# A change to a kernel

A Trainium2 kernel in raw Bass. Each change is traced through the code before it is run; then its result is given, and at the end why.

## The inputs

From the reference program:

~~~python
D_MODEL = 1024
BATCH = 1
SEQ = 256
DEPTH = 2
N_A_LAYERS = DEPTH // 2
N_B_LAYERS = DEPTH - N_A_LAYERS
QB = 128
DA_HEAD_DIM = 64
DA_HEADS = D_MODEL // (2 * DA_HEAD_DIM)
DA_QK = DA_HEADS * 2 * DA_HEAD_DIM
DA_V = DA_HEADS * 2 * DA_HEAD_DIM
DA_IN = 2 * DA_QK + DA_V + DA_V
LAMBDA_INIT = tuple(0.8 - 0.6 * math.exp(-0.3 * l) for l in range(N_A_LAYERS))
SB_HEAD_DIM = 64
SB_HEADS = D_MODEL // SB_HEAD_DIM
SB_W = SB_HEADS * SB_HEAD_DIM
SB_IN = SB_W + SB_W
ROPE_THETA = 500000.0
ROT_DIM = DA_HEAD_DIM // 4
RMS_EPS = 1e-6
N_AB_LAYERS = (DEPTH + 1) // 2
N_C_LAYERS = DEPTH // 2
M_HEADS = 4
M_QK_DIM = 64
M_V_DIM = 128
M_CHUNK = 64
GATE_SOFTCAP = 15.0
G_HEADS = 4
G_K_DIM = 128
G_V_DIM = 128
G_CHUNK = 64
SHORT_CONV = 4
C_HEADS = 8
C_K_DIM = D_MODEL // C_HEADS
C_V_DIM = D_MODEL // C_HEADS
C_CHUNK = 32
D_FF = 2816
FFN_CONV = 3
EPS = 1e-6
M_QK = M_HEADS * M_QK_DIM
M_V = M_HEADS * M_V_DIM
G_QK = G_HEADS * G_K_DIM
G_V = G_HEADS * G_V_DIM
def setup_inputs(seed=0):
    out = dict(first_inputs(seed))
    for name, value in second_inputs(seed + 1).items():
        if name != "x":
            out[name + "_2"] = value
    return out
def setup_inputs(seed=0):
    import zlib
    import numpy as np
    out = dict(_drawn_inputs(seed))
    spreads = {}
    factors = {'a_q_norm': 3.567,
     'a_k_norm': 3.083,
     'a_lk2': 8.0,
     'a_subln': 2.781,
     'kv_norm': 4.094,
     'b_norm': 3.904,
     'norm_gains_2': 3.275,
     'ab_m_norm_2': 8.0,
     'ab_g_a_log_2': 8.0,
     'ab_g_dt_bias_2': 3.098,
     'ab_g_norm_2': 8.0,
     'c_lb_logits_2': 8.0,
     'c_norm_2': 8.0,
     'ffn_conv_b_2': 8.0}
    for name, (base, spread) in spreads.items():
        noise = np.random.default_rng([zlib.crc32(name.encode()), seed]).standard_normal(out[name].shape)
        drawn = base * np.exp(spread * noise) if base else spread * noise
        out[name] = __import__('jax').numpy.asarray(drawn.astype(out[name].dtype))
    for name, factor in factors.items():
        out[name] = (out[name] * factor).astype(out[name].dtype)
    return out
~~~

## The kernel

This version passes the check below. Parts that the changes do not touch are left out, as marked.

~~~python
import itertools
import math
import numpy as np
import concourse.bass as bass
from concourse import mybir
F32 = mybir.dt.float32
F32R = mybir.dt.float32r
I32 = mybir.dt.int32
ALU = mybir.AluOpType
ACT = mybir.ActivationFunctionType
AX = mybir.AxisListType
P = 128
D = 1024
S = 256
ST = S // P
KT = D // P
NC = 512
# ... lines 18 to 36 left out
    at = 0
# ... lines 38 to 49 left out
def _const():
    at = 0
    for name, n in [("causal_neg", P), ("cos", ST * ROT // 2), ("sin", ST * ROT // 2), ("upper", P),
                    ("after", P), ("sb_neg", P), ("neg_ones", P), ("ones", P), ("sb_mask", 3 * P), ("sb_bias", 3 * P),
                    ("levels", HB * (len(LEVELS) - 1)), ("ident64", HB), ("select", 4 * P), ("near", 16 * FAR), ("near_ident", NEAR)]:
        CONST[name] = (at, n)
        at += n
    return at
N_CONST = _const()
FIRST_CONST = CONST["upper"][0]
N_FIRST = P + KT
def constant_table():
    t = np.zeros((P, N_CONST), np.float32)
    r, c = np.arange(P)[:, None], np.arange(P)[None, :]
    def put(name, value):
        at, n = CONST[name]
        t[:, at:at + n] = value
    put("upper", r <= c)
    put("after", r > c)
    put("sb_neg", -(r >= c).astype(np.float32))
    put("neg_ones", -1.0)
    put("ones", 1.0)
    put("causal_neg", np.where(c <= r, 0.0, NEG))
    strict = (r < c).astype(np.float32)
    full = np.ones((P, P), np.float32)
    put("sb_mask", np.concatenate([strict, full, strict], 1))
    put("sb_bias", np.where(np.concatenate([strict, full, strict], 1) > 0, 0.0, NEG))
    rb, cb = r % HB, np.arange(HB)[None, :]
    put("levels", np.concatenate([(rb // (2 * n) == cb // (2 * n)) & (rb // n % 2 == 0) & (cb // n % 2 == 1)
                                  for n in LEVELS[:-1]], 1))
    put("ident64", rb == cb)
    half = ROT // 2
    inv = np.power(np.float32(ROPE_THETA), -np.arange(half, dtype=np.float32) / np.float32(half))
    ang = np.arange(S, dtype=np.float32)[:, None] * inv.astype(np.float32)[None, :]
    for name, f in (("cos", np.cos), ("sin", np.sin)):
# ... lines 85 to 91 stand in the diff
    put("near_ident", near == np.arange(NEAR)[None, :])
    return t
PAR = {}
def _par():
    at = 0
    for name, n in [("qk_gain", 2 * DA_DIM), ("lam_in", 4 * DA_DIM), ("gate_bias", 16), ("a_log", 4), ("qk_col", 2)]:
        PAR[name] = (at, n)
        at += n
    return at
N_PAR = _par()
FFN_LAG = 4
HIDDEN = FFN_LAG + 2
def small_parameters(a):
    cols, par = np.zeros((P, 6 * P), np.float32), np.zeros((P, N_PAR), np.float32)
    def put(name, value):
        v = value.reshape(-1, P)
        cols[:, ROW[name]:ROW[name] + v.shape[0]] = v.T
    put("a_norm", a["a_norm"][0])
    put("kv_norm", a["kv_norm"])
    put("b_norm", a["b_norm"][0])
    put("subln", a["a_subln"][0])
    for l in range(2):
        put(f"n{l}0", a["norm_gains_2"][l, 0])
        put(f"n{l}2", a["norm_gains_2"][l, 2])
    put("m_norm", a["ab_m_norm_2"][0])
    put("g_norm", a["ab_g_norm_2"][0])
    put("c_norm", a["c_norm_2"][0])
    put("lb", a["c_lb_logits_2"])
# ... lines 120 to 190 left out
        self.queue, self.done, self.value = queue, nc.alloc_semaphore(f"{name}_done"), {}
# ... lines 192 to 194 left out
    def mark(self, *step):
        self.count += 1
        if step:
            self.value[step] = self.count
        return 1
    def also(self, *step):
        self.value[step] = self.count
    def wait_ge(self, other, *step):
        value = other.value.get(step, 1)
        if self.met.get(other.done.name, 0) < value:
            self.met[other.done.name] = value
            self.q.wait_ge(other.done, value)
def build(nc, a, out):
# ... lines 208 to 240 left out
    psum = nc.alloc_psum_tensor("psum", [P, 8, NC], F32)
    def c_(name, lo=0, hi=None):
        at, n = CONST[name]
        return const[:, at + lo:at + (n if hi is None else hi)]
# ... lines 245 to 268 left out
    def blk(j):
        return slice((j % 2) * P, (j % 2 + 1) * P)
    ident = first[:, 0:P]
# ... lines 272 to 288 left out
    def dve_lo():
# ... lines 290 to 294 left out
        dve.q.tensor_tensor(w_lo[i % SPLIT][:, :], raw[i % RAW][:, :], w_hi[i % SPLIT][:, :].bitcast(F32),
                            ALU.subtract).then_inc(dve.done, dve.mark("lo", i))
# ... lines 297 to 301 left out
    def mm(o, lhs, rhs, start=True, stop=True, loose=False):
        kw = {"skip_group_check": True} if loose else {}
        return pe.q.matmul(o, lhs, rhs, start=start, stop=stop, **kw)
# ... lines 305 to 309 left out
    def tr(o, src, n=P):
        return pe.q.transpose(o, src, ident[0:n, 0:n])
    def pe_idle(n):
        for _ in range(n):
            mm(psum[:, 0, 0:P], ident, ident)
# ... lines 315 to 320 left out
    def pe_quarter(name, c, i, kind, src_t, u, pair, free=(), free1=(), first=False, between=None):
# ... lines 322 to 329 left out
        for b in range(2):
# ... lines 331 to 335 left out
            for kk in range(PK):
                k = i * PK + kk
                if kind == "tokens":
                    last = mm3(psum[:, banks[b], :], [v[:, k, b * P:(b + 1) * P] for v in src_t],
                               (hi[:, kk, :], lo[:, kk, :]), k == 0, k == KT - 1)
                else:
                    if first:
                        pe.wait_ge(dve, u, "lo", i, kk)
                    for f in (2 * b, 2 * b + 1):
                        fs = slice(f * P, (f + 1) * P)
# ... lines 346 to 356 left out
    def token_products(n, i, t, src_t, bank):
        hi, lo = (view(w[n % SPLIT], 0, PK, NC) for w in (w_hi, w_lo))
        for kk in range(PK):
            k = i * PK + kk
            last = mm3(psum[:, bank, :], [v[:, k, t * P:(t + 1) * P] for v in src_t], (hi[:, kk, :], lo[:, kk, :]),
# ... lines 362 to 373 left out
    def act_token_half(name, c, dst, pair, norm=None):
# ... lines 375 to 379 left out
        act.q.activation(dst[:, 0], psum[:, 2 * pair, :], ACT.Copy, scale=scale).then_inc(
            act.done, act.mark("ev", name, c))
    def dve_token_half(name, c, dst, pair, norm=None):
        dve.wait_ge(pe, "half1", name, c)
        if norm:
            dve.wait_ge(act, "rstd", norm, 1)
            dve.q.tensor_scalar(dst[:, 1], psum[:, 2 * pair + 1, :], norm_rstd[norm][1], None, ALU.mult).then_inc(
                dve.done, dve.mark("ev", name, c))
        else:
            dve.q.tensor_copy(dst[:, 1], psum[:, 2 * pair + 1, :]).then_inc(dve.done, dve.mark("ev", name, c))
    def act_feature_half(name, c, dst, pair, scale=1.0):
        act.wait_ge(pe, "half0", name, c)
        act.q.activation(dst[:, 0:2, :], psum[:, 2 * pair, :].rearrange("p (f t) -> p f t", f=2), ACT.Copy,
                         scale=scale).then_inc(act.done, act.mark("ev", name, c))
    def dve_feature_half(name, c, dst, pair, scale=1.0):
        dve.wait_ge(pe, "half1", name, c)
        dve.q.tensor_scalar(dst[:, 2:4, :], psum[:, 2 * pair + 1, :].rearrange("p (f t) -> p f t", f=2), scale, None,
# ... lines 397 to 400 left out
    def act_rstd(sums, n, dst, *step, eps=eps1):
        act.wait_ge(pool, "eps")
        act.q.activation(dst, sums, ACT.Ln, scale=1.0 / n, bias=eps).then_inc(act.done, act.mark("ln", *step))
        act.wait_ge(act, "ln", *step)
        act.q.activation(dst, dst, ACT.Exp, scale=-0.5).then_inc(act.done, act.mark("rstd", *step))
# ... lines 406 to 408 left out
        sums, rstd = norm_sums[name], norm_rstd[name]
# ... lines 410 to 421 left out
    def dve_rms_diag(name):
        for t in range(ST):
            dve.wait_ge(act, "rstd", name, t)
            last = dve.q.tensor_scalar(rms_diag[:, t, :], ident, norm_rstd[name][t], None, ALU.mult)
        last.then_inc(dve.done, dve.mark("rms_diag", name))
    def pe_rms_row(name, bank, *free):
# ... lines 428 to 430 left out
        for t in range(ST):
            last = mm(psum[:, bank, t * P:(t + 1) * P], c_("ones"), rms_diag[:, t, :])
        last.then_inc(pe.done, pe.mark("rms_row", name))
    def dve_rms_row(name, bank):
        dve.wait_ge(pe, "rms_row", name)
        dve.q.tensor_copy(rms_row, psum[:, bank, 0:S]).then_inc(dve.done, dve.mark("rms_row", name))
    def dve_feature_rms(name, c, dst, pair, scale, norm):
        dve.wait_ge(dve, "rms_row", norm)
        for b in range(2):
            dve.wait_ge(pe, f"half{b}", name, c)
            dve.q.scalar_tensor_tensor(dst[:, 2 * b:2 * b + 2, :],
                                       psum[:, 2 * pair + b, :].rearrange("p (f t) -> p f t", f=2), scale,
                                       rms_row.unsqueeze(1).broadcast_to([P, 2, S]), ALU.mult, ALU.mult).then_inc(
                dve.done, dve.mark(EV[b], name, c))
    def pe_feature(name, src, kk, ready, bank=None):
        b = 4 + kk if bank is None else bank
        for step in ready:
            pe.wait_ge(*step)
        for j in range(2):
            for t in range(ST):
                last = tr(psum[:, b, (j * ST + t) * P:(j * ST + t + 1) * P],
# ... lines 452 to 455 left out
    def act_first_features(name, dst, gain):
        act.wait_ge(pe, "turned", name, 0)
        for k in range(2):
            act.q.activation(dst[0][:, k, :], x_turned(k), ACT.Copy, scale=gain(k)).then_inc(
                act.done, act.mark("hi", name, 0, k))
    def dve_first_features(name, dst, gain):
        for k in range(2):
            dve.wait_ge(act, "hi", name, 0, k)
            dve.q.scalar_tensor_tensor(dst[1][:, k, :], x_turned(k), gain(k), dst[0][:, k, :].bitcast(F32), ALU.mult,
                                       ALU.subtract).then_inc(dve.done, dve.mark(name, "lo", 0, k))
        dve.also(name, "lo", 0)
    def act_feature(name, kk, dsts, turned=None, bank=None):
        b = 4 + kk if bank is None else bank
# ... lines 469 to 474 left out
    def dve_feature(name, kk, dsts, bank=None):
        b = 4 + kk if bank is None else bank
        dve.wait_ge(act, "hi", name, kk)
        for (hi, lo), gain in dsts:
            for j in range(2):
                k, x = 2 * kk + j, psum[:, b, j * S:(j + 1) * S]
                if gain:
                    last = dve.q.scalar_tensor_tensor(lo[:, k, :], x, gain(k), hi[:, k, :].bitcast(F32), ALU.mult,
                                                      ALU.subtract)
                else:
                    last = dve.q.tensor_tensor(lo[:, k, :], x, hi[:, k, :].bitcast(F32), ALU.subtract)
# ... lines 486 to 507 left out
    def dve_head_norm(name, dst, o, gates, heads, sq, ready):
        sums, rstd = head_sums[name], head_rstd[name]
        for step in ready:
            dve.wait_ge(*step)
        for t in range(ST):
            dve.q.tensor_tensor(dst[:, t], o[:, t], gates[:, t], ALU.mult).then_inc(dve.done, dve.mark("gated", name, t))
        for t in range(ST):
            dve.wait_ge(act, "square", name, t)
            dve.q.tensor_reduce(sums[:, t, :], sq[:, t], AX.X, ALU.add).then_inc(dve.done, dve.mark("sums", name, t))
        dve.wait_ge(act, "rstd", name)
        for t in range(ST):
            dve.wait_ge(dve, "gated", name, t)
            dve.q.tensor_tensor(dst[:, t], dst[:, t], rstd[:, t, :].unsqueeze(2).broadcast_to([P, heads, P]),
                                ALU.mult).then_inc(dve.done, dve.mark("heads", name, t))
    def dve_add(name, c):
        for t in range(ST):
            dst = x_res[:, t, c * NC:(c + 1) * NC]
            dve.wait_ge(pe, f"half{t}", name, c)
            dve.q.tensor_tensor(dst, psum[:, 2 * c + t, :], dst, ALU.add).then_inc(
# ... lines 527 to 530 left out
    def pool_post_gain(layer, which, *ready):
        for step in ready:
            pool.wait_ge(*step)
        gain = a["norm_gains_2"][layer, which, :].rearrange("(a n) -> a n", a=1).broadcast_to([P, D])
# ... lines 535 to 568 left out
    def act_first_hi(half):
        act.q.wait_ge(arrived[0] if half else in_half, 16)
        cs = slice(half * NC, (half + 1) * NC)
        act.q.activation(w_hi[0][:, cs], raw[0][:, cs], ACT.Copy).then_inc(act.done, act.mark("first_hi", half))
        if half:
            act.also("hi", 0)
    def dve_first_lo(half):
        dve.wait_ge(act, "first_hi", half)
        cs = slice(half * NC, (half + 1) * NC)
        dve.q.tensor_tensor(w_lo[0][:, cs], raw[0][:, cs], w_hi[0][:, cs].bitcast(F32), ALU.subtract).then_inc(
# ... lines 579 to 622 left out
    def sp_x(kk):
        cs = slice(kk * S, (kk + 1) * S)
        sp.q.dma_start(x_res[:, :, cs], a["x"][0].rearrange("(t p) d -> p t d", p=P)[:, :, cs]).then_inc(in_x[kk], 16)
# ... lines 626 to 674 left out
    tile_cols = [slice(0, P), slice(P, 3 * P)]
# ... lines 676 to 681 left out
        at = 4 * A_COLS[c]
# ... lines 683 to 688 left out
    def pe_a_quarter(n):
        c = 3 + n // 4
        pe_quarter("A", c, n % 4, "tokens", u_t, "na", 0, *by_bank(a_evicted(c - 1)))
# ... lines 692 to 713 left out
    def pe_a_turn(c):
# ... lines 715 to 721 left out
        for t in range(ST):
            for j in range(4):
                last = tr(psum[:, b + t, j * P:(j + 1) * P], a_chunk(c)[:, t, j * P:(j + 1) * P])
# ... lines 725 to 749 left out
    def dve_a_rope(c):
        x = a_groups(c)
        if c % 2:
            dve.wait_ge(act, "rstd", "A.qk", c)
            dve.q.tensor_tensor(x, x, qk_rstd[:, c].unsqueeze(3).broadcast_to([P, ST, 8, DA_DIM]), ALU.mult).then_inc(
# ... lines 755 to 758 left out
        for i, part in enumerate((t1, t2, t1, t2)):
            last = dve.q.tensor_tensor(parts[:, i], part, turns[:, c % 2, i].unsqueeze(2).broadcast_to([P, ST, 8, 8]),
# ... lines 761 to 763 left out
        dve.q.tensor_tensor(t1, parts[:, 0], parts[:, 1], ALU.subtract)
        dve.q.tensor_tensor(t2, parts[:, 2], parts[:, 3], ALU.add).then_inc(dve.done, dve.mark("A.rope", c))
    def pe_a_scores(h):
# ... lines 767 to 773 left out
        rows = [slice(64 * c, 64 * c + 64) for c in range(2)]
        for c, r in enumerate(rows):
            mm(sc[:, c, 0:P], qt[r, h, 0:P], kt[r, h, 0:P], True, False, True)
        for c, r in enumerate(rows):
# ... lines 778 to 781 left out
    def pe_a_mixed(h):
# ... lines 783 to 790 left out
        for j in range(3):
            last = tr(bt[:, j * P:(j + 1) * P], mixed[h % 2][:, j * P:(j + 1) * P])
        last.then_inc(pe.done, pe.mark("A.mix_turned", h))
    def pe_a_values(h):
        z, vh = h % 2, slice(h * P, (h + 1) * P)
# ... lines 796 to 849 left out
    def dve_a_out(h):
        dve.wait_ge(pe, "A.value", h)
        dve.q.tensor_tensor(ao_tok[:, :, h * P:(h + 1) * P], bo[:, 0:S].rearrange("p (t n) -> p t n", t=ST),
                            inv[:, h, :, 0].unsqueeze(2).broadcast_to([P, ST, P]), ALU.mult).then_inc(
            dve.done, dve.mark("A.out", h))
    def pair_cols(e):
        return slice(e * S, (e + 1) * S)
# ... lines 857 to 874 left out
    def dve_a_pair_norm(e):
# ... lines 876 to 878 left out
        dve.q.tensor_tensor(y, y, ao_rstd[:, e].unsqueeze(3).broadcast_to([P, ST, 2, P]), ALU.mult).then_inc(
# ... lines 880 to 886 left out
    def pe_a_out(n):
        c, i = A_FIRST[n]
        free = [[(act, "A.mixT", DA_HEADS - 1), (dve, "A.out", DA_HEADS - 1)]] if c else by_bank(a_evicted(7))
        pe_quarter("Ao", c, i, "tokens", u2_t, "ya", c, *free)
    def pe_a():
        pe_a_first()
        for i in range(1, 4):
            pe_quarter("A", 0, i, "tokens", u_t, "na", 0, A_BEFORE[0], between=pe_a_turns if i == 1 else None)
        pe_chunk("A", 1, "tokens", u_t, "na", a_pair(1), A_BEFORE[1])
        for i in range(4):
            pe_quarter("A", 2, i, "tokens", u_t, "na", 0, *by_bank(A_BEFORE[2]))
# ... lines 898 to 931 left out
    def act_a():
# ... lines 933 to 939 left out
        act.q.activation(ident_r[:, :], ident, ACT.Copy)
        act.q.activation(causal_r[:, 0:P], c_("causal_neg"), ACT.Copy)
        act.q.activation(causal_r[:, P:2 * P], ident, ACT.Copy, scale=0.0)
        act.q.activation(causal_r[:, 2 * P:], c_("causal_neg"), ACT.Copy).then_inc(act.done, act.mark("A.causal"))
# ... lines 944 to 1011 left out
    def dve_a_lambda():
        dve.wait_ge(act, "A.lam_e")
        dve.q.tensor_tensor(neg_lam, lam_e[:, 1:2], lam_e[:, 0:1], ALU.subtract).then_inc(
            dve.done, dve.mark("A.neg_lam"))
        dve.wait_ge(dve, "A.neg_lam")
        dve.q.tensor_scalar(neg_lam, neg_lam, LAMBDA_INIT, None, ALU.subtract).then_inc(dve.done, dve.mark("A.lam"))
    def dve_a_parameters():
        dve.q.wait_ge(in_gain, 32)
        for at in (0, 64):
            last = dve.q.memset(qk_col[at:at + ROT, :], 1.0)
        last.then_inc(dve.done, dve.mark("A.qk_col"))
        for i, (name, half) in enumerate((("cos", 0), ("sin", 1), ("sin", 0), ("cos", 1))):
            last = dve.q.tensor_tensor(
                turns[:, :, i], c_(name).rearrange("p (t d) -> p t d", t=ST).unsqueeze(1).broadcast_to([P, 2, ST, 8]),
                qk_gain[:, :, 8 * half:8 * half + 8].unsqueeze(2).broadcast_to([P, 2, ST, 8]), ALU.mult)
# ... lines 1027 to 1138 left out
    def pe_b_quarter(n):
        if n < 16:
            c = 4 + n // 4
            pe_quarter("B", c, n % 4, "tokens" if c < 6 else "features", u_t if c < 6 else u2_t, "nb" if c < 6 else "nb2", 0,
# ... lines 1143 to 1158 left out
    def pe_b_scores(hp):
# ... lines 1160 to 1163 left out
        rows = [slice(64 * c, 64 * c + 64) for c in range(2)]
        for c, r in enumerate(rows):
            mm(zz[:, c, 0:S], kt[r, hp, 0:P], qt[r, hp, :], True, False, True)
        for c, r in enumerate(rows):
            mm(zz[:, c, S:384], kt[r, hp, P:S], qt[r, hp, P:S], False, False, True)
        for c in range(2):
            last = mm(zz[:, c, :].rearrange("p (j n) -> p j n", n=P)[:, 0:3:2, :], ident_r[:, :],
                      sb_bias_r[:, :].unsqueeze(1).broadcast_to([P, 2, P]), False, True, True)
# ... lines 1172 to 1181 left out
    def pe_b_value(hp):
        i, bank = hp % 2, 2 + hp % 2
# ... lines 1184 to 1188 left out
        heads = [(c, slice(64 * c, 64 * c + 64), slice((2 * hp + c) * 64, (2 * hp + c) * 64 + 64)) for c in range(2)]
        for c, r, vh in heads:
            mm(psum[r, bank, 0:S], bv_tok[:, 0, vh], stick[i][:, c, 0:S], True, False, True)
        for c, r, vh in heads:
            last = mm(psum[r, bank, P:S], bv_tok[:, 1, vh], stick[i][:, c, S:384], False, True, True)
        last.then_inc(pe.done, pe.mark("B.value", hp))
    YB_PART = (0, 0, 1, 2)
    def yb_tiles(kk):
        return slice(2 * kk, 2 * kk + 2)
# ... lines 1198 to 1202 left out
    def dve_yb(kk):
        dve.wait_ge(act, "hi", "yb", kk)
        dve.q.tensor_tensor(u2_t[1][:, yb_tiles(kk), :], by_t[:, yb_tiles(kk), :],
                            u2_t[0][:, yb_tiles(kk), :].bitcast(F32), ALU.subtract).then_inc(
# ... lines 1207 to 1217 left out
    def act_b_neg():
        act.q.wait_ge(in_const, 16)
        act.q.activation(sb_neg_r[:, :], c_("sb_neg"), ACT.Copy)
        act.q.activation(neg_ones_r[:, :], c_("neg_ones"), ACT.Copy)
        act.q.activation(sb_bias_r[:, :], c_("sb_bias", 0, P), ACT.Copy).then_inc(act.done, act.mark("B.neg"))
# ... lines 1223 to 1247 left out
    def dve_b_soft(hp):
# ... lines 1249 to 1254 left out
        dve.q.tensor_tensor(soft_lo[i][:, :, :], soft[i], soft_hi[i][:, :, :].bitcast(F32), ALU.subtract).then_inc(
            dve.done, dve.mark("B.soft", hp))
    B_PARTS = (slice(0, 4), slice(4, 6), slice(6, 8))
    def dve_b_gated(part):
        tiles = B_PARTS[part]
# ... lines 1260 to 1272 left out
    def dve_lower_bounds():
# ... lines 1274 to 1276 left out
        dve.q.tensor_tensor(lbe, lg, lbm.unsqueeze(1).broadcast_to([P, 2, 8]), ALU.subtract).then_inc(
# ... lines 1278 to 1283 left out
        dve.q.tensor_tensor(lbe, lbe, lbs.unsqueeze(1).broadcast_to([P, 2, 8]), ALU.mult).then_inc(
# ... lines 1285 to 1288 left out
        dve.q.tensor_tensor(lb, lb, lbe[:, 0, :], ALU.subtract).then_inc(dve.done, dve.mark("C.lb5"))
# ... lines 1290 to 1295 left out
    def pe_b():
# ... lines 1297 to 1325 left out
        for n, (c, i) in enumerate(A_OUT):
            pe_quarter("Bo", c, i, "tokens", u2_t, "yb", c,
# ... lines 1328 to 1437 left out
    c_row, b_row = view(big, 5128, S), view(big, 5384, S)
# ... lines 1439 to 1443 left out
    gu, gu_f = view(scr, 0, 4, ST, P), view(scr, 0, 2, NC)
    kd, state = view(scr, 0, 4, P), view(scr, 512, 4, P)
    dg = view(scr, 1024, 8, P)
    attn = view(scr, 2048, 8, P)
    at_ = view(scr, 3072, 8, P)
    at_near, at_far = view(scr, 4096, 8, HB), view(scr, 4608, 8, HB)
    cm = [view(scr, 5120 + i * 512, 8, HB) for i in range(2)]
    v_new, rhs = view(scr, 4096, ST, 4, P), view(scr, 5120, ST, 4, P)
    xb = view(scr, 6144, 2, 2, 4, HB)
    o_raw = view(scr, 6144, ST, 4, P)
    xt = view(scr, 7168, 8, P)
    yy = view(scr, 8192, 8, HB)
    g_sq = view(scr, 8192, ST, 4, P)
    gq, gk, gv = cv[:, 4:8, :], cv[:, 8:12, :], cv[:, 12:16, :]
    g_tok, th = tiny(ST, 16), tiny(ST, 8)
    f_soft, a_pos, a_s, a_s2, a_log1, beta, gate, u_tok, a_tok, enm = [tiny(ST, 4) for _ in range(10)]
    ln_rk, rk, b_rk, eps_q = [tiny(ST, 4) for _ in range(4)]
    ea, eg, b_eg = tiny(4), tiny(4), tiny(4)
    den, nd = tiny(ST, 4), tiny(ST, 4)
    half_rstd = tiny(ST)
    id4 = ident.unsqueeze(1).broadcast_to([P, 4, P])
    LAST = len(LEVELS) - 1
    K_, Q_, V_, M_ = range(4)
    AB_PAIR = (0, 1, 0, 1, 0, 1, 1)
    def quad(buf, q):
        return buf[:, 4 * q:4 * q + 4, :]
    def b4(b):
        return psum[:, b, :].rearrange("p (j n) -> p j n", n=P)
# ... lines 1472 to 1478 stand in the diff
        return v.unsqueeze(2).broadcast_to([P, 4, P])
    def ab_evicted(c):
        return [(dve, "ev", "AB", c)] if c < 4 else [(act, "ev", "AB", c)] if c > 4 else evicted("AB", c)
    AB_FREE = {0: [[(dve, "Bo", "x0", 0)], [(dve, "Bo", "x0", 1)]], 1: [[(dve, "Bo", "x", 0)], [(dve, "Bo", "x", 1)]]}
    def pe_ab_quarter(c, i):
        free = AB_FREE.get(c) or by_bank(ab_evicted(5 if c == 6 else c - 2))
        pe_quarter("AB", c, i, "features" if c < 4 else "tokens", u_t, "n00", AB_PAIR[c], *free)
    def act_gate_w():
        act.q.wait_ge(in_gate_w, 16)
        act.wait_ge(dve, "B.gated", 2)
        act.q.activation(gate_hi[:, :, :], gate_w[:, :, :], ACT.Copy).then_inc(act.done, act.mark("AB.gate_w"))
    def dve_gate_w():
        dve.wait_ge(act, "AB.gate_w")
        dve.q.tensor_tensor(gate_lo[:, :, :], gate_w[:, :, :], gate_hi[:, :, :].bitcast(F32), ALU.subtract).then_inc(
            dve.done, dve.mark("AB.gate_w"))
    def pe_gate_rows():
        pe.wait_ge(dve, "AB.gate_w")
        for k in range(KT):
            if k % 2 == 0:
                pe.wait_ge(dve, "n00", "lo", k // 2)
            last = mm3(psum[0:16, 4, 0:S], (gate_hi[:, k, :], gate_lo[:, k, :]), [v[:, k, :] for v in u_t], k == 0,
                       k == KT - 1)
        last.then_inc(pe.done, pe.mark("AB.gate_rows"))
    def dve_gate_rows():
        dve.wait_ge(pe, "AB.gate_rows")
        dve.q.tensor_copy(g_row[0:16, :], psum[0:16, 4, 0:S]).then_inc(dve.done, dve.mark("AB.g_row"))
    def pe_gate_tokens():
        pe.wait_ge(dve, "AB.g_row")
        for t in range(ST):
            last = tr(psum[:, 5, t * 16:(t + 1) * 16], g_row[0:16, t * P:(t + 1) * P], 16)
# ... lines 1509 to 1532 left out
    def dve_gates():
# ... lines 1534 to 1547 left out
        for term in (15, 13, 11, 9, 7, 5, 3):
            dve.wait_ge(dve, "AB.series", term + 2)
            dve.q.scalar_tensor_tensor(a_log1, a_log1, 1.0 / term, a_s2, ALU.add, ALU.mult).then_inc(
                dve.done, dve.mark("AB.series", term))
        dve.wait_ge(dve, "AB.series", 3)
        dve.q.scalar_tensor_tensor(a_log1, a_log1, 1.0, a_s, ALU.add, ALU.mult).then_inc(
            dve.done, dve.mark("AB.series", 1))
        dve.wait_ge(dve, "AB.series", 1)
        dve.q.tensor_scalar(a_log1, a_log1, 2.0, None, ALU.mult).then_inc(dve.done, dve.mark("AB.log1"))
        dve.wait_ge(dve, "AB.log1")
        dve.q.scalar_tensor_tensor(a_log1, g_tok[:, :, 8:12], 0.0, a_log1, ALU.max, ALU.add).then_inc(
            dve.done, dve.mark("AB.softplus"))
        dve.wait_ge(dve, "AB.softplus")
        dve.wait_ge(act, "AB.ea")
        dve.q.scalar_tensor_tensor(gate, a_log1, -1.0, ea.unsqueeze(1).broadcast_to([P, ST, 4]), ALU.mult,
                                   ALU.mult).then_inc(dve.done, dve.mark("AB.gate"))
    def pe_u():
        pe.wait_ge(act, "AB.f_ln")
        pe.wait_ge(dve, "AB.g_row")
        mm(psum[:, 4, 0:4], c_("upper"), f_soft[:, 0, :])
        mm(psum[:, 4, 4:8], c_("ones"), f_soft[:, 0, :], True, False)
        mm(psum[:, 4, 4:8], c_("upper"), f_soft[:, 1, :], False, True).then_inc(pe.done, pe.mark("AB.u"))
    def dve_u():
        dve.wait_ge(pe, "AB.u")
        dve.q.tensor_copy(u_tok, tok_heads(psum[:, 4, 0:8])).then_inc(dve.done, dve.mark("AB.u"))
        dve.wait_ge(dve, "AB.u")
        dve.wait_ge(act, "AB.tanh")
        dve.q.scalar_tensor_tensor(a_tok, th[:, :, 0:4], 15.0, u_tok, ALU.mult, ALU.add).then_inc(
            dve.done, dve.mark("AB.a_tok"))
# ... lines 1577 to 1592 stand in the diff
        dve.q.tensor_tensor(enm, u_tok, tok_heads(psum[:, 4, 0:8]), ALU.subtract).then_inc(dve.done, dve.mark("AB.enm"))
    def act_enm():
        act.wait_ge(dve, "AB.enm")
        act.q.activation(enm, enm, ACT.Exp).then_inc(act.done, act.mark("AB.enm"))
    CONV = {K_: (8, "conv_g", 12, 4), Q_: (4, "conv_g", 12, 0), V_: (12, "conv_g", 12, 8), M_: (0, "conv_m", 4, 0)}
    def dve_ab_evict(c):
        if c >= 2:
            dve.wait_ge(act, "tap3", c - 2, 3)
            dve.wait_ge(dve, "conv", c - 2)
        dve_feature_rms("AB", c, raw_cv[c % 2], AB_PAIR[c], 1.0, "n00")
    def act_tap3(c):
        tiles, taps, stride, base = CONV[c]
        act.wait_ge(dve, "ev", "AB", c)
        for f in range(4):
            act.q.activation(cv[:, tiles + f, :], raw_cv[c % 2][:, f, :], ACT.Copy,
                             scale=col(taps, 3 * stride + base + f)).then_inc(act.done, act.mark("tap3", c, f))
    def dve_taps_of(c, fs):
        tiles, taps, stride, base = CONV[c]
        for tap in (2, 1, 0):
            back = 3 - tap
            for f in fs:
                if tap == 2:
                    dve.wait_ge(act, "tap3", c, f)
                else:
                    dve.wait_ge(dve, "tap", c, tap + 1, f)
                dst = cv[:, tiles + f, :]
                dve.q.scalar_tensor_tensor(dst[:, back:], raw_cv[c % 2][:, f, 0:S - back],
                                           col(taps, tap * stride + base + f), dst[:, back:], ALU.mult,
                                           ALU.add).then_inc(dve.done, dve.mark("tap", c, tap, f))
        dve.also("conv", c)
    def act_v_product(n):
        tiles, taps, stride, base = CONV[V_]
        if n < 2:
# ... lines 1626 to 1633 left out
    def pool_v_add(n):
# ... lines 1635 to 1638 left out
        dst = gv[:, :, n + 1:]
        pool.q.tensor_tensor(dst, dst, taps_out[n % 2][:, :, 0:S - n - 1], ALU.add).then_inc(
# ... lines 1641 to 1644 left out
        tiles = CONV[c][0]
# ... lines 1646 to 1653 left out
    def pe_ss(c, bank, free):
        pe.wait_ge(act, "AB.sq", c)
        pe.wait_ge(*free)
        for t in range(ST):
            for h in range(4):
                last = mm(psum[:, bank, 8 + t * 4 + h:9 + t * 4 + h], sq_qk[c][:, h, t * P:(t + 1) * P], c_("ones", 0, 1))
        last.then_inc(pe.done, pe.mark("AB.ss", c))
    def pe_gsum():
        pe.wait_ge(pool, "AB.gu")
        pe.wait_ge(dve, "rms_row", "n00")
        for i in range(2):
            last = mm(psum[:, 6 + i, :], c_("after"), gu_f[:, i, :])
        last.then_inc(pe.done, pe.mark("AB.gsum"))
    def pe_eg():
        pe.wait_ge(dve, "AB.gate")
        mm(psum[:, 5, 0:4], c_("upper"), gate[:, 1, :]).then_inc(pe.done, pe.mark("AB.eg"))
    def act_eg():
        act.wait_ge(pe, "AB.eg")
        act.q.activation(eg, psum[:, 5, 0:4], ACT.Exp).then_inc(act.done, act.mark("AB.eg"))
    def act_rk():
        act.wait_ge(pe, "AB.ss", K_)
        act.wait_ge(pool, "eps")
        act.q.activation(ln_rk, tok_heads(psum[:, 5, 8:16]), ACT.Ln, bias=eps1).then_inc(act.done, act.mark("AB.ln_ss"))
        act.wait_ge(act, "AB.ln_ss")
        act.q.activation(ln_rk, ln_rk, ACT.Copy, scale=-0.5).then_inc(act.done, act.mark("AB.ln_rk"))
        act.wait_ge(act, "AB.ln_rk")
        act.q.activation(rk, ln_rk, ACT.Exp).then_inc(act.done, act.mark("AB.rk"))
    def act_dg():
        act.wait_ge(pe, "AB.gsum")
        act.wait_ge(act, "AB.ln_rk")
        for h in range(4):
            for t in range(ST):
                last = act.q.activation(dg[:, 2 * h + t, :], psum[:, 6 + h // 2, (h % 2) * S + t * P:][:, 0:P], ACT.Exp,
                                        bias=ln_rk[:, t, h:h + 1])
            if h % 2:
                last.then_inc(act.done, act.mark("AB.dg", h // 2))
    def dve_b_rk():
        dve.wait_ge(act, "AB.rk")
        dve.wait_ge(dve, "AB.beta")
        dve.q.tensor_tensor(b_rk, beta, rk, ALU.mult).then_inc(dve.done, dve.mark("AB.b_rk"))
        dve.wait_ge(act, "AB.eg")
        dve.wait_ge(dve, "AB.b_rk")
        dve.q.tensor_tensor(b_eg, b_rk[:, 1, :], eg, ALU.mult).then_inc(dve.done, dve.mark("AB.b_eg"))
    def pe_b_rows():
# ... lines 1698 to 1715 stand in the diff
        pe.wait_ge(act, "AB.eg")
        pe.wait_ge(dve, "AB.b_row")
        for j in range(8):
            last = mm(psum[:, 4 + j // 4, (j % 4) * P:(j % 4 + 1) * P], gk[:, j // 2, blk(j)], gk[:, j // 2, blk(j)])
            if j % 4 == 3:
                last.then_inc(pe.done, pe.mark("AB.kk", j // 4))
# ... lines 1722 to 1728 stand in the diff
            dve.wait_ge(dve, "AB.at0", q)
            for dst, g, cols in ((at_near, 0, 0), (at_near, 1, 1), (at_far, 0, 1)):
                r, cols = halves[g], halves[cols]
                last = dve.q.tensor_tensor(quad(dst, q)[halves[side(q, g)]], quad(at_, q)[r, :, cols],
                                           b4(4 + q)[r, :, cols], ALU.mult)
            last.then_inc(dve.done, dve.mark("AB.at", q))
    def pe_kq():
        pe.wait_ge(act, "cv", Q_)
        for q in range(2):
            pe.wait_ge(dve, "AB.at0", q)
            for j in range(4 * q, 4 * q + 4):
                last = mm(psum[:, 6 + q, (j % 4) * P:(j % 4 + 1) * P], gk[:, j // 2, blk(j)], gq[:, j // 2, blk(j)])
            last.then_inc(pe.done, pe.mark("AB.kq", q))
    def pe_k_t():
        pe.wait_ge(dve, "AB.at", 1)
        for h in range(4):
            last = tr(psum[:, 5, h * P:(h + 1) * P], gk[:, h, 0:P])
        last.then_inc(pe.done, pe.mark("AB.k_t"))
    def dve_attn():
        for q in range(2):
            dve.wait_ge(pe, "AB.kq", q)
            dve.q.tensor_tensor(quad(attn, q), quad(dg, q), b4(6 + q), ALU.mult).then_inc(
                dve.done, dve.mark("AB.attn", q))
    def dve_kd():
        dve.wait_ge(pe, "AB.k_t")
        for h in range(4):
            last = dve.q.tensor_scalar(kd[:, h, :], psum[:, 5, h * P:(h + 1) * P], dg[:, 2 * h, P - 1:P], None, ALU.mult)
        last.then_inc(dve.done, dve.mark("AB.kd"))
    def dve_eps_q():
        dve.wait_ge(pe, "AB.ss", Q_)
        dve.q.tensor_scalar(eps_q, tok_heads(psum[:, 4, 8:16]), EPS, P * EPS, ALU.add, ALU.mult).then_inc(
            dve.done, dve.mark("AB.eps_q"))
    halves = (slice(0, HB), slice(HB, P))
# ... lines 1762 to 1769 left out
    def pe_cm_t():
        pe.wait_ge(pool, "AB.cm", 0)
        for q in range(2):
            pe.wait_ge(dve, *(("AB.kd",) if q else ("AB.eps_q",)))
            for j in range(4):
                for g in halves:
                    last = mm(h4(4 + q)[g, j, :], cm[0][g, 4 * q + j, :], ident[g, g])
            last.then_inc(pe.done, pe.mark("AB.cm_t", q))
    def dve_level0():
        id64 = c_("ident64").unsqueeze(1).broadcast_to([P, 4, HB])
# ... lines 1780 to 1807 left out
    def act_yy(i):
        g = slice(0, P) if i < LAST else halves[1]
# ... lines 1810 to 1836 left out
    def dve_xx(i):
        for q in range(2):
            dve.wait_ge(pe, "AB.xy", i, q)
            dst = xb[:, q].rearrange("p x j n -> p (x j n)")
            change = psum[:, 5:7, :].rearrange("p b n -> p (b n)")[:, S:S + NC] if q else psum[:, 7, :]
            dve.q.tensor_tensor(dst, dst, change, ALU.subtract).then_inc(dve.done, dve.mark("AB.xx", i, q))
    def act_xt():
        for q in range(2):
            act.wait_ge(dve, "AB.xx", LAST - 1, q)
        for g in halves:
            last = act.q.activation(xt.rearrange("p (q j) n -> p q j n", q=2)[g, :, :, g], xb[g, :, 1], ACT.Copy)
        last.then_inc(act.done, act.mark("AB.xt"))
    def dve_xt():
        for q in range(2):
            dve.wait_ge(pe, "AB.xy", LAST, q)
            dve.q.tensor_scalar(quad(xt, q)[0:HB, :, HB:P], h4(4 + q)[0:HB], -1.0, None, ALU.mult).then_inc(
                dve.done, dve.mark("AB.xt", q))
    def pool_xt():
        pool.wait_ge(pool, "AB.cm", 5)
        pool.q.memset(xt[HB:P, :, 0:HB], 0.0).then_inc(pool.done, pool.mark("AB.xt0"))
    def pool_cm(i):
        if i == 0:
            for q in range(2):
                pool.wait_ge(dve, "AB.at", q)
        elif i == 2:
            pool.wait_ge(dve, "AB.xx", 0, 1)
            pool.wait_ge(pe, "AB.cm_t", 1)
        elif i > 2:
            pool.wait_ge(pe, "AB.cx", i - 2, 1)
        pool.q.tensor_tensor(cm[i % 2], at_near, level_mask(i).unsqueeze(1).broadcast_to([P, 8, HB]), ALU.mult).then_inc(
            pool.done, pool.mark("AB.cm", i))
# ... lines 1868 to 1874 stand in the diff
        dve.wait_ge(pe, "AB.cb")
        for c in (2, 3):
            dve.wait_ge(dve, "ev", "AB", c)
        dve.wait_ge(dve, "conv", M_)
        dve.wait_ge(act, "tap3", M_, 3)
        dve.wait_ge(act, "AB.product", 2)
        for h in range(M_HEADS):
            cb = psum[:, h // 2, (h % 2) * S:(h % 2 + 1) * S]
            dve.q.tensor_scalar(dm[:, h, 0:S], cb, a_tok[:, 0, h:h + 1], 0.0, ALU.subtract, ALU.max)
            last = dve.q.tensor_scalar(dm[:, h, S:384], cb[:, P:S], a_tok[:, 1, h:h + 1], 0.0, ALU.subtract, ALU.max)
        last.then_inc(dve.done, dve.mark("AB.dm"))
    def act_dm():
        act.wait_ge(dve, "AB.dm")
        act.q.activation(dm, dm, ACT.Exp, scale=-1.0).then_inc(act.done, act.mark("AB.dm"))
    def dve_dm_causal():
        diag = dm.rearrange("p h (j n) -> p h j n", n=P)[:, :, 0:3:2, :]
        dve.wait_ge(act, "AB.dm")
        dve.q.tensor_tensor(diag, diag, c_("upper").unsqueeze(1).unsqueeze(1).broadcast_to([P, 4, 2, P]),
                            ALU.mult).then_inc(dve.done, dve.mark("AB.dm_causal"))
    def pe_m_scores(e):
        pe.wait_ge(act, "cv", M_)
        pe.wait_ge(dve, *(("AB.hm", 0) if e else ("AB.dm",)))
        heads = [(h, slice(64 * (h % 2), 64 * (h % 2) + 64), psum[:, h % 2, 0:384]) for h in (2 * e, 2 * e + 1)]
        for h, r, sc in heads:
            mm(sc[:, 0:S], cv[r, 2 + h // 2, 0:P], cv[r, h // 2, :])
        for h, r, sc in heads:
            mm(sc[:, S:384], cv[r, 2 + h // 2, P:S], cv[r, h // 2, P:S]).then_inc(pe.done, pe.mark("AB.sc", h))
    def dve_m_scores(e):
        dve.wait_ge(dve, "AB.dm_causal")
# ... lines 1904 to 1915 left out
    def dve_m_out(e):
        hs = slice(2 * e, 2 * e + 2)
# ... lines 1918 to 1924 left out
        dve.wait_ge(act, "AB.enm")
        dve.q.tensor_tensor(den[:, :, hs], den[:, :, hs], enm[:, :, hs], ALU.max).then_inc(
# ... lines 1927 to 1930 left out
        for t in range(ST):
            last = dve.q.tensor_tensor(hm[:, t, hs], o[:, t, :, 0:P],
                                       den[:, t, hs].unsqueeze(2).broadcast_to([P, 2, P]), ALU.mult)
# ... lines 1934 to 1949 left out
    def dve_m_heads():
# ... lines 1951 to 1953 left out
        dve.q.tensor_tensor(y, y, head_rstd["M"].unsqueeze(3).broadcast_to([P, ST, 4, P]), ALU.mult).then_inc(
# ... lines 1955 to 1964 left out
        sums = head_sums["G"][:, t, :]
# ... lines 1966 to 1990 left out
    def act_yab(kk):
        act_feature("yab", kk, [(u2_t, gain_of("m_norm"))], bank=YAB_BANK[kk])
    def dve_yab(kk):
        dve_feature("yab", kk, [(u2_t, gain_of("m_norm"))], YAB_BANK[kk])
    def pe_v_t():
        pe.wait_ge(act, "cv", V_)
        for t in range(ST):
            pe.wait_ge(dve, "AB.xx", LAST - 1, 1 - t)
            for h in range(4):
                last = tr(psum[:, 6 + t, h * P:(h + 1) * P], gv[:, h, t * P:(t + 1) * P])
# ... lines 2001 to 2042 left out
    def dve_ks():
# ... lines 2044 to 2049 left out
        dve.q.tensor_tensor(rhs[:, 1], rhs[:, 1], tmp, ALU.subtract).then_inc(dve.done, dve.mark("AB.rhs1"))
# ... lines 2051 to 2072 left out
    def pe_mix0(n):
        c, i = A_OUT[n]
        free = by_bank(ab_evicted(6)) if c else [[(dve, "yab", "lo", 0)], [(dve, "yab", "lo", 1)]]
        pe_quarter("mix0", c, i, "tokens", u2_t, "yab", c, *free)
    def pe_ab():
# ... lines 2078 to 2098 left out
        pe.wait_ge(dve, "AB.c_row")
        pe_eg()
        pe_ss(K_, 5, (dve, "AB.c_row"))
# ... lines 2102 to 2366 left out
    def pool_ab():
# ... lines 2368 to 2372 left out
        pool.q.tensor_tensor(gu, c_("upper").unsqueeze(1).unsqueeze(1).broadcast_to([P, 4, ST, P]),
                             gate.rearrange("p t h -> p h t").unsqueeze(3).broadcast_to([P, 4, ST, P]),
# ... lines 2375 to 2388 left out
        pool.q.tensor_tensor(attn, attn, c_("upper").unsqueeze(1).broadcast_to([P, 8, P]), ALU.mult).then_inc(
# ... lines 2390 to 2396 left out
    def dve_mix_gain(l, c, t):
        cs = slice(c * NC, (c + 1) * NC)
        dve.wait_ge(pe, f"half{t}", f"mix{l}", c)
        dve.q.tensor_tensor(mix_gained[:, t, cs], psum[:, 2 * c + t, :], post_gain[:, cs], ALU.mult).then_inc(
# ... lines 2401 to 2435 left out
    def dve_mix_end(l, name):
        for t in range(ST):
# ... lines 2438 to 2444 left out
            for c in range(2):
                cs = slice(c * NC, (c + 1) * NC)
                dve.wait_ge(dve, "mix_gain", l, c, t)
                dve.q.scalar_tensor_tensor(x_res[:, t, cs], mix_gained[:, t, cs], post_rstd[name][:, t:t + 1],
                                           x_res[:, t, cs], ALU.mult, ALU.add).then_inc(
                    dve.done, dve.mark(name, "x" if c else "x0", t))
    def dve_mix_join(l, name, kk):
        t, cs = ST - 1, slice(kk * S, (kk + 1) * S)
        dve.wait_ge(dve, "mix_gain", l, kk // 2, t)
        dve.q.scalar_tensor_tensor(x_res[:, t, cs], mix_gained[:, t, cs], post_rstd[name][:, t:t + 1],
                                   x_res[:, t, cs], ALU.mult, ALU.add).then_inc(dve.done, dve.mark(name, "join", kk))
        if kk % 2:
            dve.also(name, "x" if kk == 3 else "x0", t)
    def pe_x_turn(norm, t, kk):
        for j in range(2):
            k = 2 * kk + j
            last = tr(x_turned(k)[:, t * P:(t + 1) * P], x_res[:, t, k * P:(k + 1) * P])
# ... lines 2462 to 2485 left out
    def pe_up(l, j, name):
        for part in range(2):
# ... lines 2488 to 2491 left out
            for group in ((0, 1, 2, 3),) if j else ((0, 1), (2, 3)):
# ... lines 2493 to 2497 left out
                for i in range(2):
                    for kk in group:
                        if part + kk // 2 == 0:
                            pe.wait_ge(dve, f"n{l}2", "lo", 0, kk)
                        k, bank = part * KT // 2 + kk, 2 * (j % 2) + i
                        mm(psum[:, bank, :], hi[:, i, kk, :], u_both[:, k, :, :].rearrange("p a s -> p (a s)"), k == 0,
                           False, True)
                for i in range(2):
                    for kk in group:
                        k, bank = part * KT // 2 + kk, 2 * (j % 2) + i
                        last = mm(psum[:, bank, 0:S], lo[:, i, kk, :], u_f[0][:, k, :], False, k == KT - 1, True)
            last.then_inc(pe.done, pe.mark("used", n))
        pe.also("up", l, j)
    def act_up(l, j):
        bank = 2 * (j % 2)
# ... lines 2513 to 2515 left out
        act.q.activation(up_sum[j % 2], psum[:, bank:bank + 2, 0:S], ACT.Copy).then_inc(act.done, act.mark("up", l, j))
    def dve_up_sum(l, j):
        bank = 2 * (j % 2)
        dve.wait_ge(act, "up", l, j)
        dve.q.tensor_tensor(up_sum[j % 2], psum[:, bank:bank + 2, S:2 * S], up_sum[j % 2], ALU.add).then_inc(
# ... lines 2521 to 2523 left out
        dve.q.tensor_tensor(up_sum[j % 2], up_sum[j % 2], rms_row.unsqueeze(1).broadcast_to([P, 2, S]),
# ... lines 2525 to 2560 left out
    def dve_hid(l, j):
        dve.wait_ge(act, "hid", l, j)
        dve.q.tensor_tensor(hid[j % HIDDEN][1][:, :], prod[j % 2], hid[j % HIDDEN][0][:, :].bitcast(F32),
                            ALU.subtract).then_inc(dve.done, dve.mark("hid", l, j))
# ... lines 2565 to 2674 left out
    def dve_ffn_gain(l, t, c):
        cs = slice(c * NC, (c + 1) * NC)
        dve.wait_ge(act, "square", f"f{l}", t, c)
        dve.q.tensor_tensor(ffn_gained[:, t, cs], ffn_out[:, t, cs], post_gain[:, cs], ALU.mult).then_inc(
# ... lines 2679 to 2684 left out
    def dve_ffn_add(l, t, c):
        cs = slice(c * NC, (c + 1) * NC)
        dve.wait_ge(act, "rstd", f"f{l}", t)
        dve.wait_ge(dve, "times_gain", f"f{l}", t, c)
        dve.q.scalar_tensor_tensor(x_res[:, t, cs], ffn_gained[:, t, cs], post_rstd[f"f{l}"][:, t:t + 1],
                                   x_res[:, t, cs], ALU.mult, ALU.add).then_inc(
# ... lines 2691 to 2709 left out
    def dve_ffn_join(l, kk):
        t, cs = ST - 1, slice(kk * S, (kk + 1) * S)
        dve.wait_ge(act, "rstd", f"f{l}", t)
        dve.wait_ge(dve, "times_gain", f"f{l}", t, kk // 2)
        dve.q.scalar_tensor_tensor(x_res[:, t, cs], ffn_gained[:, t, cs], post_rstd[f"f{l}"][:, t:t + 1],
                                   x_res[:, t, cs], ALU.mult, ALU.add).then_inc(
# ... lines 2716 to 2728 left out
        at = 8192 if n == 4 else at + 4096 // n
# ... lines 2730 to 2735 left out
    def heads_of(g):
        return slice(4 * g, 4 * g + 4)
    def group_cols(g):
        return slice(g * NC, (g + 1) * NC)
# ... lines 2740 to 2752 left out
    def pe_c_quarter(n):
        c = n // 4
        free = [[(dve, "up_read", 0, FT - 2), (dve, "up_read", 0, FT - 1)]] if c < 2 else by_bank(c_evicted(c - 2))
        pe_quarter("C", c, n % 4, "features" if c < 4 else "tokens", u_t, "n10", c % 2, *free,
# ... lines 2757 to 2789 left out
    def dve_c_q(g):
        hs = heads_of(g)
        dve.wait_ge(act, "C.silu", g)
        dve.q.tensor_tensor(cq[:, hs, :], cq[:, hs, :], q_scale[:, hs].unsqueeze(2).broadcast_to([P, 4, S]),
# ... lines 2794 to 2811 left out
    def c_whole(n, g, half):
        blocks = whole[n].rearrange("p (g b two) -> p g b two", g=2, two=2)[:, g, :, half]
        return blocks.unsqueeze(2).broadcast_to([P, GB // (2 * n), n])
# ... lines 2815 to 2828 left out
    def dve_c_diag(g):
        dve.wait_ge(pe, "C.diag", g)
        dve.q.tensor_tensor(group_near(g), psum[:, c_bank(1, g), 0:8 * NEAR].rearrange("p (j n) -> p j n", n=NEAR),
                            c_("near_ident").unsqueeze(1).broadcast_to([P, 8, NEAR]), ALU.mult).then_inc(
# ... lines 2833 to 2872 left out
    def dve_c_right(i, g):
# ... lines 2874 to 2878 left out
        dst = c_pair(qd, n, g, 1)
        dve.q.tensor_tensor(dst, dst, c_whole(n, g, 0), ALU.mult).then_inc(dve.done, dve.mark("C.right", i, g))
    def dve_c_left(i, g):
# ... lines 2882 to 2884 left out
        dst = c_pair(kd_f, n, g, 0)
        dve.q.tensor_tensor(dst, dst, c_whole(n, g, 1), ALU.mult).then_inc(dve.done, dve.mark("C.left", i, g))
    def dve_c_kept(i, g):
# ... lines 2888 to 2893 left out
        dst = group_near(g).rearrange("p j (b two n) -> p j b two n", two=2, n=n)[:, :, :, 1, :]
        mask = c_("near", 16 * i, 16 * (i + 1)).rearrange("p (b n) -> p b n", n=n)
        src = psum[:, c_bank(i, g), 0:128].rearrange("p (j b n) -> p j b n", j=8, n=n)
        dve.q.copy_predicated(dst, mask.bitcast(I32).unsqueeze(1).broadcast_to([P, 8, 16 // n, n]), src).then_inc(
            dve.done, dve.mark("C.kept", i, g))
    def act_c_near(g):
        act.wait_ge(dve, "C.kept", FAR - 1, g)
        act.wait_ge(pool, "C.att0")
        for lo in range(0, P, NEAR):
            block = slice(lo, lo + NEAR)
            last = act.q.activation(group_att(g)[block, :, block], group_near(g)[block], ACT.Copy)
        last.then_inc(act.done, act.mark("C.near", g))
    def act_c_kept(i, g):
# ... lines 2907 to 2910 left out
        for b in range(P // (2 * n)):
            rows_in_block = slice(2 * n * b, 2 * n * b + n)
# ... lines 2913 to 2919 left out
    def pe_c_out(g):
# ... lines 2921 to 2924 left out
        for t in range(ST):
            if t == 1:
                pe.wait_ge(act, "C.att1", g)
            for h in range(4 * g, 4 * g + 4):
                o, vh = psum[:, 4 + 2 * g + t, (h % 4) * P:(h % 4 + 1) * P], slice(h * P, (h + 1) * P)
# ... lines 2930 to 2963 left out
    def pe_mix1(n):
        c, i = A_OUT[n]
        pe_quarter("mix1", c, i, "tokens", y_t, "yc", c, *by_bank(c_evicted(6 + c)))
# ... lines 2967 to 3165 left out
    for engine in (pe, act, dve, pool, sp):
# ... lines 3167 to 3183 left out
~~~

## The check

Each version is built for the chip and then run in the instruction-level simulator with its race detector on. The run must end, and the outputs must be finite and agree with the reference within bounds. A version can fail by a data race, a semaphore race, a deadlock, NaN or inf, wrong values, a read of memory that it has not written, or a refusal by the build. The simulator fills memory that was never written with NaN and refuses most reads of bytes that still belong to an earlier tile. The race detector takes semaphore waits and drains, with what follows from them, as order. Queue order serves between TensorE's matmuls and transposes, except in the row-tile case below; on another engine it does not order a compute instruction's write after an earlier compute instruction's read, whatever the distance. It also counts as data races, when nothing orders them, two engines on one PSUM bank and 32-partition quadrant, reads included; two matmuls from different row tiles of one tiling mode into one bank and quadrant; and two Pool instructions in which different Q7 cores both read or both write the same 16 partitions, the cores being counted from each operand's start partition. A wait on an engine's compute instruction covers its earlier compute instructions. Most reads of SBUF or PSUM bytes last written under another tensor's name are refused, padding included.

## Change 1, to the kernel above

~~~diff
--- before.py
+++ after.py
@@ -85,7 +85,7 @@
         put(name, f(ang).astype(np.float32).reshape(ST, P, half).transpose(1, 0, 2).reshape(P, -1))
     sel = np.zeros((P, 4, P), np.float32)
     for h in range(4):
-        sel[h, h] = 1.0
+        sel[64 * (h // 2) + h % 2, h] = 1.0
     put("select", sel.reshape(P, -1))
     near, c = np.arange(P)[:, None] % NEAR, np.arange(16)[None, :]
     put("near", np.concatenate([(near // (2 * n) == c // n) & (near // n % 2 == 0) for n in LEVELS[:FAR]], 1))
@@ -1472,7 +1472,13 @@
     def level_mask(i):
         return c_("levels", i * HB, (i + 1) * HB)
     def row_bcast(rows_of, h, dst):
-        return mm(dst, c_("select", h * P, (h + 1) * P)[0:4, :], rows_of[0:4, :])
+        rows = slice(64 * (h // 2), 64 * (h // 2) + 2)
+        return mm(dst, c_("select", h * P, (h + 1) * P)[rows, :], rows_of[rows, :])
+    HEAD_ROWS = 66
+    def head_rows_out(bank, t, tokens):
+        for at in (0, 64):
+            last = mm(psum[at:at + 2, bank, t * P:(t + 1) * P], tokens[:, t, at // 32:at // 32 + 2], ident)
+        return last
     def tok_heads(v):
         return v.rearrange("p (t h) -> p t h", t=ST)
     def over_heads(v):
@@ -1577,16 +1583,19 @@
     def pe_a_rows():
         pe.wait_ge(dve, "AB.a_tok")
         for t in range(ST):
-            last = tr(psum[0:4, 5, t * P:(t + 1) * P], a_tok[:, t, :])
+            last = head_rows_out(5, t, a_tok)
         last.then_inc(pe.done, pe.mark("AB.a_rows"))
     def dve_c_row():
         dve.wait_ge(pe, "AB.a_rows")
-        dve.q.tensor_tensor_scan(c_row[0:4, :], c_("ones")[0:4, 0:1].broadcast_to([4, S]), psum[0:4, 5, 0:S], 0.0,
+        dve.q.tensor_tensor_scan(c_row[0:HEAD_ROWS, :], c_("ones")[0:HEAD_ROWS, 0:1].broadcast_to([HEAD_ROWS, S]),
+                                 psum[0:HEAD_ROWS, 5, 0:S], 0.0,
                                  ALU.mult, ALU.max).then_inc(dve.done, dve.mark("AB.c_row"))
     def pe_c_tokens():
         pe.wait_ge(dve, "AB.c_row")
         for t in range(ST):
-            last = tr(psum[:, 4, t * 4:t * 4 + 4], c_row[0:4, t * P:(t + 1) * P], 4)
+            for at in (0, 64):
+                r, cs = slice(at, at + 2), slice(t * 4 + at // 32, t * 4 + at // 32 + 2)
+                last = pe.q.transpose(psum[:, 4, cs], c_row[r, t * P:(t + 1) * P], ident[r, r])
         last.then_inc(pe.done, pe.mark("AB.c_tok"))
     def dve_enm():
         dve.wait_ge(pe, "AB.c_tok")
@@ -1698,18 +1707,18 @@
         pe.wait_ge(dve, "AB.b_rk")
         pe.wait_ge(dve, "AB.enm")
         for t in range(ST):
-            last = tr(psum[0:4, 4, t * P:(t + 1) * P], b_rk[:, t, :])
+            last = head_rows_out(4, t, b_rk)
         last.then_inc(pe.done, pe.mark("AB.b_rows"))
     def dve_b_rows():
         dve.wait_ge(pe, "AB.b_rows")
-        dve.q.tensor_copy(b_row[0:4, :], psum[0:4, 4, 0:S]).then_inc(dve.done, dve.mark("AB.b_row"))
+        dve.q.tensor_copy(b_row[0:HEAD_ROWS, :], psum[0:HEAD_ROWS, 4, 0:S]).then_inc(dve.done, dve.mark("AB.b_row"))
     def pe_b_bcast():
         pe.wait_ge(dve, "AB.b_row")
-        for q in range(2):
-            pe.wait_ge(act, "AB.dg", q)
-            for h in (2 * q, 2 * q + 1):
-                last = row_bcast(b_row, h, psum[:, 6 + q, (h % 2) * S:(h % 2 + 1) * S])
-            last.then_inc(pe.done, pe.mark("AB.b_bcast", q))
+        pe.wait_ge(act, "AB.dg", 0)
+        pe.wait_ge(act, "AB.dg", 1)
+        for h in (0, 2, 1, 3):
+            last = row_bcast(b_row, h, psum[:, 6 + h // 2, (h % 2) * S:(h % 2 + 1) * S])
+        last.then_inc(pe.done, pe.mark("AB.b_bcast"))
     def pe_kk():
         pe.wait_ge(act, "cv", K_)
         pe.wait_ge(act, "AB.rk")
@@ -1722,7 +1731,7 @@
     def dve_at():
         for q in range(2):
             dve.wait_ge(act, "AB.dg", q)
-            dve.wait_ge(pe, "AB.b_bcast", q)
+            dve.wait_ge(pe, "AB.b_bcast")
             dve.q.tensor_tensor(quad(at_, q), quad(dg, q), b4(6 + q), ALU.mult).then_inc(
                 dve.done, dve.mark("AB.at0", q))
             dve.wait_ge(pe, "AB.kk", q)
@@ -1868,7 +1877,7 @@
     def pe_cb():
         for step in ab_evicted(4):
             pe.wait_ge(*step)
-        for h in range(4):
+        for h in (0, 2, 1, 3):
             last = row_bcast(c_row, h, psum[:, h // 2, (h % 2) * S:(h % 2 + 1) * S])
         last.then_inc(pe.done, pe.mark("AB.cb"))
     def dve_dm():
~~~

### Trace

1. Hunks in order.
 - Constants: `sel[64 * (h // 2) + h % 2, h] = 1.0` moves the select rows of heads 0..3 from 0,1,2,3 to 0,1,64,65.
 - Helpers: `row_bcast` takes two partitions at 0 or 64. The new `head_rows_out` issues two matmuls with M=2 into `psum[at:at+2, bank, ...]`. `HEAD_ROWS = 66`.
 - `pe_a_rows` / `dve_c_row` / `pe_c_tokens`: bank 5 rows 0:2 and 64:66, a scan over 66 partitions, and transposes of two-row slices into bank 4 columns 0:8.
 - `pe_b_rows` / `dve_b_rows`: bank 4 rows 0:2 and 64:66, and a copy of 66 partitions.
 - `pe_b_bcast`: both `AB.dg` waits come first, heads run 0,2,1,3, banks 6 and 7, one mark `("AB.b_bcast",)` in place of two.
 - `dve_at`: waits for the single mark.
 - `pe_cb`: heads run 0,2,1,3 over banks 0 and 1.

2. Select indexing. For h=0 the row is 0, h=1 row 1, h=2 row 64, h=3 row 65. `row_bcast` uses `rows = slice(64 * (h // 2), 64 * (h // 2) + 2)`: 0:2 for h=0,1 and 64:66 for h=2,3. For h=3 the stationary slice is `select[64:66, 3P:4P]`, zero on row 64 and one on row 65, so the product is row 65 broadcast. Width 4*P of the table is unchanged and `sel[65, 3]` is inside 128 partitions. The values are right.

3. `head_rows_out`. At `at`=0 the stationary operand is `tokens[:, t, 0:2]` (K=128, M=2); at 64 it is `tokens[:, t, 2:4]`. The moving operand is `ident` (128 by 128). Output [2, 128] lands at partition 0 or 64 with out[m, n] = tokens[n, m], so head 2 goes to row 64 and head 3 to row 65, matching the select. The start partitions 0 and 64 are legal column tiles. Do the two writes into one bank conflict? Both have K=128, so they use the whole row extent and differ only in column tile, and the quadrants are 0 and 2. The Trainium skill (PSUM) says different column tiles may access one bank at the same time. For t=0 then t=1 in one quadrant, `start=True` clears only bits, and nothing accumulates; the data of columns 0:128 stays. Closed.

4. `dve_c_row` now reads `psum[0:66, 5, 0:S]`, of which rows 2:64 are not written by `pe_a_rows`. Were they ever written? Bank 5 is part of `psum`, one tensor; `pe_feature` with the default bank `b = 4 + kk` writes `psum[:, b, ...]` for 2*ST=4 blocks of 128 columns, that is all 512 columns of all partitions, where kk=1 uses bank 5. Which calls use the default is in lines left out, but values in these rows are only stale bytes of the same name. The scan runs along the free dimension, so rows 2:64 cannot leak into rows 0, 1, 64, 65. Consumers read only `rows`. `c_row` is written by the scan on 0:66 before any read. The same holds for `b_row` and bank 4. Operand quadrants: `c_("ones")[0:66, 0:1]` and PSUM both start at partition 0. Order against PE: `dve.wait_ge(pe, "AB.a_rows")` covers earlier PE instructions. No failure shown by the printed lines.

5. `pe_c_tokens`. For each t the loop runs at=0 then at=64:
 - t=0, at=0: `r`=0:2, `cs`=0:2, `transpose(psum[:, 4, 0:2], c_row[0:2, 0:128], ident[0:2, 0:2])`.
 - t=0, at=64: `r`=64:66, `cs`=2:4, `transpose(psum[:, 4, 2:4], c_row[64:66, 0:128], ident[64:66, 64:66])`.
 - t=1, at=0: `cs`=4:6; t=1, at=64: `cs`=6:8.
 Column order is t*4 + head, which `tok_heads(psum[:, 4, 0:8])` in `dve_enm` expects, and the diagonal identity block is correct, so the arithmetic is right.

6. Are these four transposes safe against each other? A transpose is a matmul whose contraction lies on the input's partitions. At at=0 K=2 sits in rows 0:2, row tile 0; at at=64 it sits in rows 64:66, row tile 64. The Trainium skill's tensor-engine page states that the row tile comes from where the operands start in SBUF. Both have M=128, so they are tiles of one tiling mode, and each output names all 128 partitions of bank 4, hence the same four quadrants.
 The before code had one row tile only: `c_row[0:4, ...]` at partition 0 into the same bank.

7. What could order row tile 0 against row tile 64? The only wait is `pe.wait_ge(dve, "AB.c_row")` before the loop. Between the transposes there is no instruction and no wait, and only the last carries an increment (`AB.c_tok`). Queue order does not serve across row tiles. The Trainium skill's PSUM page says different row tiles are not able to access one bank at the same time, that software must synchronise them, and that such writes collide: an error from four fp32 columns per matmul, silently wrong sums at one or two. Disjoint columns 0:2 and 2:4 do not help, since the hazard is bank by quadrant. The check lists this pair as a data race. The suspicion does not close.

8. Do `pe_b_bcast` and `pe_cb` show the same? Order 0,2,1,3 gives banks 6,7,6,7 and row tiles 0,64,0,64, so bank 6 gets only row tile 0 and bank 7 only row tile 64. `pe_cb` gives banks 0,1,0,1 with the same split. Both avoid the hazard; elsewhere `pe_m_scores` likewise gives each row half its own bank through `psum[:, h % 2, 0:384]`. That closes these two sites, and shows that `pe_c_tokens` lacks the separation.

9. `pe_b_bcast` marks. `pe.mark("AB.b_bcast")` stores key `("AB.b_bcast",)`, and `dve_at` asks for the same key. The wait now covers all four broadcasts before at0 of q=0. Waiting for both `AB.dg` first: `act_dg` waits only on `AB.gsum` and `AB.ln_rk`, neither of which depends on `b_bcast`, so no cycle appears. Whether another left-out line still asks for the old key with q is not visible.

10. `dve_b_rows` widening: bank 4 quadrants 0 to 2 are read after `AB.b_rows`, and `pe_kk`, the next writer of bank 4 among the printed functions, waits for `dve, "AB.b_row"`. Closed.

11. Weighing. Values, indices, widths and marks agree. The fault is the pair of transposes in `pe_c_tokens`, from row tiles 0 and 64 into bank 4 over all quadrants with nothing between them. It is present on every schedule, since the code issues them back to back, and it precedes `pe_b_bcast`. The forecast is a data race reported on PSUM bank 4.

Verdict before the run: it fails with a data race (chance of passing: 4 in 100).

### Result

The version failed with a data race.

~~~text
PsumBankConflict: PSUM bank conflict (core 0): PE WRITE(psum) and the earlier PE WRITE(psum) both use PSUM bank 4, partitions 0-31, and nothing orders them: the earlier instruction is PE instruction #1851 and engine PE is only synchronized with PE instructions through #1800. PSUM collision: two Tensor Engine matmuls from different row tiles (stationary operands at SBUF partitions 0 and 64, tiling mode 32x128) write the same PSUM bank quadrant (partitions 0-127 and 0-127) without ordering. The PE array runs different row tiles of one tiling mode concurrently; on trn2 this is NRT error 1004 (PSUM_COLLISION) at 4 or more fp32 columns per matmul and silently wrong sums at 1-2 columns.
Prior Instruction I-2090 :  PE Matmult wait:S[dve_done]>=317 out=[dt.float32@psum_set+2048:[[4096, 128], [1, 2]]] in=[dt.float32@first_set:[[136, 2], [1, 2]], dt.float32@big_set+5128:[[8192, 2], [1, 128]]] start_tensor_calc=True stop_tensor_calc=True is_transpose=True tile_size=(32, 128) tile_position=(0, 0) 
Current Instruction I-2091 :  PE Matmult out=[dt.float32@psum_set+2050:[[4096, 128], [1, 2]]] in=[dt.float32@first_set+8768:[[136, 2], [1, 2]], dt.float32@big_set+529416:[[8192, 2], [1, 128]]] start_tensor_calc=True stop_tensor_calc=True is_transpose=True tile_size=(32, 128) tile_position=(64, 0) 
~~~

## Trying a fix

Steps 6 and 7 found it: I-2090 and I-2091 are the t=0 transposes of `pe_c_tokens`, stationary rows 0:2 and 64:66, both writing PSUM bank 4, partitions 0-127. A repair must give these writes one row tile; contracting over `HEAD_ROWS` does so without another bank.

~~~diff
--- before.py
+++ after.py
@@ -1596,5 +1596,5 @@
             for at in (0, 64):
                 r, cs = slice(at, at + 2), slice(t * 4 + at // 32, t * 4 + at // 32 + 2)
-                last = pe.q.transpose(psum[:, 4, cs], c_row[r, t * P:(t + 1) * P], ident[r, r])
+                last = mm(psum[:, 4, cs], c_row[0:HEAD_ROWS, t * P:(t + 1) * P], ident[0:HEAD_ROWS, r])
         last.then_inc(pe.done, pe.mark("AB.c_tok"))
     def dve_enm():
~~~

All four matmuls now have K=66 from partition 0, so they share one row tile and queue order serves. Columns 0:2 and 64:66 of `ident` pick the same heads into the same columns. The new risk is rows 2:64 of `c_row`: they now enter with weight zero, harmless only while the stale bank 5 values are finite, which earlier writes make likely. A left-out user of the old `AB.b_bcast` key could also show. Passing is likelier than not. Chance of passing: 80 in 100.

The patched version passed the check.

The pass bears out that the four products share one row tile and that rows 2:64 of `c_row` did no harm in this run; the patched version was not run on a chip. One row tile was not the only possible repair, as the word "must" above has it: a bank of its own for each row tile, or an ordering wait between the writes, would also meet the rule. The patch cures the fault and gives up the two-row transposes for matmuls over 66 rows. That the stale rows of bank 5 stay finite was a guess at left-out lines, named as likely. No other printed place needs mending.

## Why change 1 failed

The rule that decides the case is the one that step 7 takes from the PSUM page: two row tiles of one tiling mode must not write one bank and quadrant unordered, and disjoint columns give no protection. In the passing kernel `tr(psum[:, 4, t * 4:t * 4 + 4], c_row[0:4, t * P:(t + 1) * P], 4)` kept both transposes in one row tile.

A chip would be harmed too: page and message give silently wrong sums at 1-2 columns, and these writes have two. The exact chip result for this transpose pair is not run.

The trace in hindsight. Steps 6 and 7 decided it, and they hold.

Step 4 rested partly on left-out lines for who filled rows 2:64 of banks 4 and 5. The patched version keeps the 66-partition scan and copy. Its matmuls in `pe_c_tokens` also read rows 2:64 of `c_row`, with weight zero, so step 4's remark that consumers read only `rows` no longer covers it; the pass shows that this did no harm in the simulator. Step 9 could not see other users of the old `AB.b_bcast` key; the patched version keeps the single mark and builds and ends. The pass also supports step 8: the alternating banks of `pe_b_bcast` and `pe_cb` are not refused.

To carry over. When operands of small matmuls or transposes are split over row tiles, as here over partitions 0 and 64, list the bank and quadrants each row tile writes; writes from two row tiles of one tiling mode need different banks, different quadrants, or an ordering wait or an explicit drain between them, and disjoint columns do not help.
